# A change to a kernel

A Trainium2 kernel in raw Bass. Each change is traced through the code before it is run; then its result is given, and at the end why.

## The inputs

From the reference program:

~~~python
D_MODEL = 1024
BATCH = 1
SEQ = 256
DEPTH = 1
MIX_WIDTH = D_MODEL
MOBA_HEAD_DIM = 64
MOBA_WIDTH = MIX_WIDTH // 2
MOBA_HEADS = MOBA_WIDTH // MOBA_HEAD_DIM
MOBA_BLOCK = 256
MOBA_TOPK = 3
MOBA_Q_CHUNK = 64
GDN_HEAD_DIM = 128
GDN_WIDTH = MIX_WIDTH - MOBA_WIDTH
GDN_HEADS = GDN_WIDTH // GDN_HEAD_DIM
GDN_CONV = 4
GDN_CHUNK = 64
N_GROUPS = 4
EXPERTS_PER_GROUP = 8
EXPERT_TOPK = 2
EXPERT_FF = D_MODEL // 4
RMS_EPS = 1e-6
IN_SPLITS = (MOBA_WIDTH, MOBA_WIDTH, MOBA_WIDTH, 3 * GDN_WIDTH, GDN_WIDTH, GDN_HEADS, GDN_HEADS)
IN_PROJ_WIDTH = 3 * MOBA_WIDTH + 4 * GDN_WIDTH + 2 * GDN_HEADS
GRID_W = 64
CTX_LEN = 256
HEAD_DIM = 64
A_HEADS = 8
A_KV_HEADS = 2
A_WINDOW = 128
A_BLOCK = 128
B_HEADS = 8
NA_MAX_KH = 8
NA_KW = 16
NA_ROW_BLOCK = 2
A_WIDTH = A_HEADS * HEAD_DIM
A_KV_WIDTH = A_KV_HEADS * HEAD_DIM
B_WIDTH = B_HEADS * HEAD_DIM
MIX_WIDTH_2 = A_WIDTH + B_WIDTH
IN_COLS = A_WIDTH + 2 * A_KV_WIDTH + 3 * B_WIDTH
N_MOD = 6
ROPE_BASE = 10000.0
EPS = 1e-6
def setup_inputs(seed=0):
    out = dict(first_inputs(seed))
    for name, value in second_inputs(seed + 1).items():
        if name != "x":
            out[name + "_2"] = value
    return out
def setup_inputs(seed=0):
    import zlib
    import numpy as np
    out = dict(_drawn_inputs(seed))
    spreads = {}
    factors = {'gdn_norm': 3.549,
     'final_norm': 2.919,
     'b_mod_2': 3.455,
     'norm1_g_2': 6.725,
     'qn_a_2': 8.0,
     'kn_a_2': 8.0,
     'sink_a_2': 8.0,
     'qn_b_2': 8.0,
     'kn_b_2': 8.0,
     'rpb_b_2': 25.646,
     'on_a_2': 13.955,
     'on_b_2': 19.901,
     'norm2_g_2': 3.933}
    for name, (base, spread) in spreads.items():
        noise = np.random.default_rng([zlib.crc32(name.encode()), seed]).standard_normal(out[name].shape)
        drawn = base * np.exp(spread * noise) if base else spread * noise
        out[name] = __import__('jax').numpy.asarray(drawn.astype(out[name].dtype))
    for name, factor in factors.items():
        out[name] = (out[name] * factor).astype(out[name].dtype)
    return out
~~~

## The kernel

This version passes the check below. Parts that the changes do not touch are left out, as marked.

~~~python
from contextlib import ExitStack
import concourse.bass as bass
import numpy as np
from concourse import mybir
F32 = mybir.dt.float32
F32R = mybir.dt.float32r
I32 = mybir.dt.int32
ALU = mybir.AluOpType
ACT = mybir.ActivationFunctionType
AX = mybir.AxisListType.X
P = 128
T = 256
NB = T // P
D = 1024
KD = D // P
# ... lines 16 to 19 left out
MH, MD = 8, 64
# ... lines 21 to 24 left out
NG, EG, NE, FF = 4, 8, 32, 256
NR = NG + NE
SLOTS = 32
EPG = P // SLOTS
ROUNDS = T // SLOTS
PASSES = NE // EPG
GRID = 64
AH, BH, HD = 8, 8, 64
# ... lines 33 to 36 left out
SLOT = 2048
NS = 8
MU = 12
LEVELS = 7
PAIRS_A = (0, 5, 1, 4, 2, 7, 3, 6)
ROUTE_POWER = 4
# ... lines 43 to 49 stand in the diff
        full = np.zeros((P, a.shape[1]), np.float32)
        full[:a.shape[0]] = a
        at[name] = (sum(c.shape[1] for c in cols), a.shape[1])
# ... lines 53 to 68 left out
    put("slots", np.tile(np.tile(np.arange(SLOTS), EPG)[None], (P, 1)))
# ... lines 70 to 101 left out
def two_blocks(nc, consts, where, i, out):
    with ExitStack() as ctx:
        def sb(name, shape, dt=F32):
            return ctx.enter_context(nc.sbuf_tensor(name, shape, dt))
        def sem(name):
            return ctx.enter_context(nc.semaphore(name))
# ... lines 108 to 112 left out
        xres = sb("residual", [P, NB, D])
        parts, end = {}, 0
        with ExitStack() as place:
            for name, first, shape in (("hidden_parts", 2048, [P, 2, 2, 512]), ("unit_parts0", 8192, [P, 2, SLOT]),
                                       ("unit_parts1", 13824, [P, 2, SLOT]), ("column_parts", 17920, [P, 2, KD, T]),
                                       ("unit_parts2", 22016, [P, 2, SLOT])):
                if first > end:
                    place.enter_context(nc.sbuf_tensor(f"before_{name}", [P, first - end], F32))
# ... lines 121 to 126 left out
        modT = sb("mod_cols", [P, 48, 2])
# ... lines 128 to 135 left out
        def ar(a, *dims):
            n = int(np.prod(dims))
            v = arena[:, a:a + n]
            if len(dims) == 1:
                return v
            names = "abcd"[:len(dims)]
            return v.rearrange(f"p ({' '.join(names)}) -> p {' '.join(names)}", **dict(zip(names[1:], dims[1:])))
# ... lines 143 to 158 left out
        csil = ar(25380, KD, 32)
        rows = ar(25636, P)
# ... lines 161 to 167 stand in the diff
        Ysb = ar(14848, 2, 512)
# ... lines 169 to 180 stand in the diff
        oT, h3T = ar(0, KD, T), ar(0, KD, T)
        hnx = ar(4096, NB, D)
        xgain = ar(8192, NB, D)
# ... lines 184 to 186 left out
        kcaT, kcbT = ar(18688, 1, T), ar(18944, 4, T)
# ... lines 188 to 192 left out
        PSV = [ctx.enter_context(nc.psum_tensor(f"psv{n}", [P, 512], F32)) for n in range(3)]
        PSA = [ctx.enter_context(nc.psum_tensor(f"psa{n}", [P, 512], F32)) for n in range(3)]
        PSX = [ctx.enter_context(nc.psum_tensor(f"psx{n}", [P, 512], F32)) for n in range(2)]
        rpb_pad = nc.dram_tensor("rpb_pad", (BH, 1024), F32, kind="Internal").ap()
        out_sum_ready, out_sum_added = sem("out_sum_ready"), sem("out_sum_added")
        tokens_gained = sem("tokens_gained")
        route_gained, logits_ready = map(sem, ("route_gained", "logits_ready"))
        halves_scaled, parts_squared = sem("halves_scaled"), sem("parts_squared")
        s_ident, s_const, s_gain, s_gate, s_rows, s_small, s_wr = map(sem, ("s_ident", "s_const", "s_gain", "s_gate", "s_rows", "s_small", "s_wr"))
        s_x = [sem(f"s_x{b}") for b in range(NB)]
        s_ctx, s_fin_bc, s_ffn_bc, s_out = map(sem, ("s_ctx", "s_fin_bc", "s_ffn_bc", "s_out"))
        s_pad0, s_pad1, s_pad2, s_bias_rows, bias_done = map(sem, ("s_pad0", "s_pad1", "s_pad2", "s_bias_rows", "bias_done"))
        v_ready, v_free, a_ready, a_free = map(sem, ("v_ready", "v_free", "a_ready", "a_free"))
        mod_ready, mod_copied = sem("mod_ready"), sem("mod_copied")
        power_req, power_done, dve_chain, act_chain = map(sem, ("power_req", "power_done", "dve_chain", "act_chain"))
        moe_unit_used, moe_onehots_picked = sem("moe_unit_used"), sem("moe_onehots_picked")
        ctx_landed, ctx_ready, ctx_copied = map(sem, ("ctx_landed", "ctx_ready", "ctx_copied"))
# ... lines 210 to 215 stand in the diff
        log_decay_done, decay_rows_done, decay_exp_done, decay_arg_done, decay_done, csil_ready, csil_done, softplus_req, softplus_done = map(
            sem, ("log_decay_done", "decay_rows_done", "decay_exp_done", "decay_arg_done", "decay_done", "csil_ready", "csil_done", "softplus_req",
                  "softplus_done"))
        corner_zeroed = sem("corner_zeroed")
        level_masked, moba_values_done, moba_values_copied = map(sem, ("level_masked", "moba_values_done", "moba_values_copied"))
        moba_max_done, moba_exp_done, moba_probs_done, delta_out_done, first_block_done, attention_added = map(
            sem, ("moba_max_done", "moba_exp_done", "moba_probs_done", "delta_out_done", "first_block_done", "attention_added"))
        route_exp_req, route_exp_done, chosen_done, trips_ready = map(
            sem, ("route_exp_req", "route_exp_done", "chosen_done", "trips_ready"))
        moe_onehots_done, moe_tokens_ready, moe_tokens_copied, moe_scatter_ready, moe_scatter_copied, moe_gate_up_done, moe_silu_done, moe_hidden_done, moe_hidden_turned, moe_hidden_copied, moe_down_done, moe_down_copied, moe_sums_ready, moe_sums_added = map(
            sem, ("moe_onehots_done", "moe_tokens_ready", "moe_tokens_copied", "moe_scatter_ready", "moe_scatter_copied", "moe_gate_up_done", "moe_silu_done", "moe_hidden_done", "moe_hidden_turned", "moe_hidden_copied", "moe_down_done",
                  "moe_down_copied", "moe_sums_ready", "moe_sums_added"))
        scores2_done, exps2_done, turned2_done, probs2_copied, heads_squared = map(sem, ("scores2_done", "exps2_done", "turned2_done", "probs2_copied", "heads_squared"))
        upper_done, lower_done, columns_split = map(sem, ("upper_done", "lower_done", "columns_split"))
# ... lines 230 to 261 left out
        trips_i = sb("trips", [P, 2], I32)
# ... lines 263 to 265 left out
        def unit512(lst, w, c0, ncols=512):
            kk = SLOT // ncols
            for k0 in range(0, KD, kk):
                lst.append((ncols, w[k0 * P:(k0 + kk) * P, c0:c0 + ncols].rearrange("(k p) n -> p k n", p=P)))
        w_in = i["w_in"].rearrange("l d n -> (l d) n")
        w_mod = i["w_mod_2"].rearrange("l d n -> (l d) n")
        w_out = i["w_out"].rearrange("l d n -> (l d) n")
        for c0 in (1536, 2048, 2560):
            unit512(pre, w_in, c0)
        pre.append((8, w_in[:, 3584:3592].rearrange("(k p) n -> p k n", p=P)))
        for c0 in (1024, 0, 512, 3072):
# ... lines 277 to 281 left out
        w_in2 = i["w_in_2"].rearrange("l d n -> (l d) n")
# ... lines 283 to 285 left out
        def mod_part(n):
            return (mp if n < MOD_LAST else late_mp)[:, n % 2, :]
        out_banks = (PSA[0], PSA[1], PSA[2], PSX[0])
        def mview(n):
            return ring[:, mslot[n], :] if n < NS else xslot[:, n - NS, :]
# ... lines 291 to 296 stand in the diff
                up_half, pair = divmod(n, 4)
                src = (w_gate, w_up)[up_half][bass.ds(e0, EPG), :, :].rearrange("e (p k) f -> p e (k f)", k=KD)
                sp.dma_start(v, src[:, :, pair * 2 * FF:(pair + 1) * 2 * FF]).then_inc(expert_landed[n], 32)
            else:
                half, fc = divmod(n - KD, 2)
                src = w_down[bass.ds(e0, EPG), fc * P:(fc + 1) * P, half * 512:half * 512 + 512]
                sp.dma_start(v, src.rearrange("e p d -> p e d")).then_inc(expert_landed[n], 32)
        post = []
        w_out2 = i["w_out_2"].rearrange("l d n -> (l d) n")
# ... lines 306 to 315 stand in the diff
        for n in range(FP):
            unit512(post, wg2, n * 256, 256)
            unit512(post, wu2, n * 256, 256)
            post.append((D, wd2[n * 256:(n + 1) * 256, :].rearrange("(k p) n -> p k n", p=P)))
        def slot_view(n, ncols, src):
# ... lines 321 to 340 left out
        at = {}
        freed, freed2 = [], []
        @block.tensor
        def _(pe):
# ... lines 345 to 361 left out
            def unit(k=1):
                nonlocal nu
                got = []
                for _ in range(k):
                    pe.wait_ge(unit_landed[nu % NS], 16 * (nu // NS + 1))
                    ncols, src = pre[nu]
# ... lines 368 to 389 left out
            def keep_busy(bank, n):
                for _ in range(n):
                    pe.matmul(bank[0:32, 0:KD * 32], csil[:, 0, :], csil.rearrange("p k c -> p (k c)"), start=True, stop=True)
# ... lines 393 to 423 left out
            def mod_products(n, units, freed):
                if n == 0:
                    pe.wait_ge(csil_done, 1)
                bank = mod_bank
                if n > 0:
                    pe.wait_ge(mod_copied, n)
                for r in range(2):
                    for j in range(4):
                        k = 4 * r + j
                        mm = pe.matmul(bank[32 * j:32 * j + 32, :], csil[:, k, :], units[r][:, j, :],
                                       start=(r == 0), stop=(r == 1))
                mm.then_inc(mod_ready, 1)
                freed.extend([(mod_ready, n + 1)] * 2)
            def mod_sums(n):
                pe.wait_ge(mod_copied, n + 1)
                bank = v_bank()
                if n in MOD_GATES:
                    pe.matmul(bank[:], c("sumrow"), mod_part(n), start=True, stop=True).then_inc(v_ready, 1)
                else:
                    for cc in range(4):
                        mm = pe.matmul(bank[:, 2 * cc:2 * cc + 2], mod_part(n)[:, cc * P:(cc + 1) * P], c("sum2"),
                                       start=True, stop=True)
                    mm.then_inc(v_ready, 1)
                at["mod", n] = nv
# ... lines 448 to 659 left out
            for kp in range(2):
                turn_pair(xres, kp, v_bank()).then_inc(v_ready, 1)
# ... lines 662 to 667 left out
            for kp in range(2, 4):
                turn_pair(xres, kp, v_bank()).then_inc(v_ready, 1)
            for half in range(2):
                freed.extend([(out_sum_ready, 2 * half + 2)] * 2)
            mXT, mCT, mG, mHT, mY, mSc = PSA[0:2], PSV[0], PSV[1], PSV[2], (PSA[2], PSX[0]), (PSX[1], PSV[0])
            def ctx_a(b, k0, k1):
                for k in range(k0, k1):
                    mm = pe.matmul(mY[b][:, 0:256], hTc[:, k, b * P:(b + 1) * P], cw_ka[:, k, :],
# ... lines 676 to 685 stand in the diff
            turn_pair(hnc, 0, a_bank()).then_inc(a_ready, 1)
            turn_pair(hnc, 1, a_bank()).then_inc(a_ready, 1)
            pe.wait_ge(v_free, nv)
# ... lines 689 to 698 stand in the diff
            pe.matmul(bank[:, 0:NE], c("before"), sel[:, 0, :], start=True, stop=True)
            pe.matmul(bank[:, NE:2 * NE], c("ones"), sel[:, 0, :], start=True, stop=False)
            pe.matmul(bank[:, NE:2 * NE], c("before"), sel[:, 1, :], start=False, stop=True).then_inc(v_ready, 1)
            bank = v_bank()
            pe.matmul(bank[:, 0:NE], c("ones"), sel[:, 0, :], start=True, stop=False)
            pe.matmul(bank[:, 0:NE], c("ones"), sel[:, 1, :], start=False, stop=True).then_inc(v_ready, 1)
            pe.wait_ge(rows_normed, 3)
            def turn_weights(t):
                pe.wait_ge(moe_onehots_done, t + 1)
                for b in range(NB):
                    mm = pe.transpose(mCT[:, b * P:(b + 1) * P], PdC[:, b, :, :].rearrange("p e s -> p (e s)"), ident)
                mm.then_inc(moe_scatter_ready, 1)
            def expert_pass(t, first=False):
# ... lines 712 to 718 stand in the diff
                        for b in range(NB):
                            mm = pe.matmul(mXT[half][:, kk * P:(kk + 1) * P], h2[:, b, k * P:(k + 1) * P],
                                           Pd[:, b, :, :].rearrange("p e s -> p (e s)"), start=(b == 0), stop=(b == 1))
                    mm.then_inc(moe_tokens_ready, 1)
                if first:
                    pe.wait_ge(v_free, nv)
                else:
# ... lines 726 to 758 stand in the diff
                for half in range(2):
                    for fc in range(2):
                        n = KD + 2 * half + fc
                        pe.wait_ge(expert_landed[n], 32 * t + 32)
# ... lines 763 to 768 left out
                for half in range(2):
                    pe.wait_ge(moe_down_copied, 2 * t + 1 + half)
# ... lines 771 to 775 left out
            expert_pass(0, first=True)
            pe.wait_ge(trips_ready, 1)
# ... lines 778 to 792 stand in the diff
                at["t", b] = nv, na
            for n, (k, ncols) in enumerate(((1, 256), (2, 512), (2, 512), (2, 512), (2, 512))):
                units = [unit2(nu2 + m) for m in range(k)]
                for b in range(NB):
# ... lines 797 to 800 left out
                    for kk in range(KD):
                        mm = pe.matmul(bank[:, 0:ncols], hTx[:, kk, b * P:(b + 1) * P], units[kk // (KD // k)][:, kk % (KD // k), :],
# ... lines 803 to 810 stand in the diff
                for cp in range(0, len(heads), 2):
                    bank = v_bank()
                    for m, cc in enumerate(heads[cp:cp + 2]):
# ... lines 814 to 819 stand in the diff
            turn_heads(lambda b, cc: cA[:, b, 0:128], [0])
            pe.wait_ge(qk2_normed, 3)
# ... lines 822 to 827 stand in the diff
            turn_heads(lambda b, cc: pB[:, b, cc * P:(cc + 1) * P], [0, 1, 2, 3])
            pe.wait_ge(v_free, nv)
            pe.wait_ge(a_free, na)
            SB = at["SB"] = (PSA[na % 3], PSA[(na + 2) % 3], PSA[(na + 1) % 3], PSV[2])
# ... lines 832 to 871 left out
            def values2(p):
                steps = []
                for n in (2 * p, 2 * p + 1):
# ... lines 875 to 878 left out
                    r0, c0 = HD * (h % 2), P * (h // 2)
# ... lines 880 to 1000 left out
        def _(sp):
# ... lines 1002 to 1004 left out
            def stream(first, end):
                for n in range(first, end):
                    ncols, src = pre[n]
# ... lines 1008 to 1027 left out
            sp.dma_start(head4[:, 0, :], v("A_log").broadcast_to((P, 4))).then_inc(s_small, 16)
            sp.dma_start(head4[:, 1, :], v("dt_bias").broadcast_to((P, 4))).then_inc(s_small, 16)
            for n, name in enumerate(("qn_a_2", "kn_a_2", "qn_b_2", "kn_b_2")):
                sp.dma_start(qkn[:, n, :], v(name).broadcast_to((P, HD))).then_inc(s_small, 16)
            sp.dma_start(sink[:], v("sink_a_2").broadcast_to((P, AH))).then_inc(s_small, 16)
            for which in range(2):
                c0 = (2 + 3 * which) * D
                sp.dma_start(gbc[:, which, :], v("b_mod_2")[:, c0:c0 + D].broadcast_to((P, D))).then_inc(s_gate, 16)
# ... lines 1036 to 1038 left out
            stream(4, early)
            sp.wait_ge(a_ready, at["z"])
            load_expert_unit(sp, 9, 0)
# ... lines 1042 to 1060 stand in the diff
                elif n in (KD + 1, KD + 3):
                    sp.wait_ge(moe_down_done, 2 * t - 1 if n == KD + 1 else 2 * t)
                else:
# ... lines 1064 to 1074 stand in the diff
            with sp.Fori(2, trips) as t:
                sp.reg_mov(first_expert, (t & (PASSES - 1)) * EPG)
                e0 = sp.snap(first_expert, min_val=0, max_val=NE - EPG)
                sp.reg_mov(first_column, (t & (PASSES - 1)) * CTX_W + CTX_C0)
                c0 = sp.snap(first_column, min_val=CTX_C0, max_val=CTX_C0 + (PASSES - 1) * CTX_W)
                for n in range(MU):
                    expert_slot_free(n, t)
# ... lines 1082 to 1093 stand in the diff
                b, half = divmod(m, 2)
                sp.wait_ge(result_done, m + 1)
                sp.dma_start(out[0, b * P:(b + 1) * P, half * 512:half * 512 + 512],
                             xres[:, b, half * 512:half * 512 + 512]).then_inc(s_out, 16)
            sp.wait_ge(s_out, 16 * 2 * NB)
        @block.scalar
        def _(act):
            na = 0
            nch = 0
            def link(ins):
                nonlocal nch
                nch += 1
                ins.then_inc(act_chain, 1)
                act.wait_ge(act_chain, nch)
# ... lines 1108 to 1114 left out
            def squares(src, dst):
                for b in range(NB):
                    act.activation(dst[:, b, :], src[:, b, :], ACT.Square, accum_out=ss[:, b:b + 1]).then_inc(squares_done, 1)
            def turned(dst, scale=None, shift=None, pairs=(1, 3)):
# ... lines 1119 to 1177 left out
            def x_mod(n):
                act.wait_ge(mod_ready, n + 1)
                if n >= 2:
                    act.wait_ge(v_ready, at["mod", n - 2])
                act.activation(mod_part(n), mod_bank[:], ACT.Copy).then_inc(mod_copied, 1)
# ... lines 1183 to 1233 left out
            act.wait_ge(v_ready, at["S"])
            act.dma_start(ffn_bc, v("ffn_norm").broadcast_to((P, D))).then_inc(s_ffn_bc, 16)
            for n in MOD_DELTA[1:]:
                x_mod(n)
            act.wait_ge(v_ready, at["delta"])
            act.dma_start(hnc[:], v("ctx_2").rearrange("a (b p) d -> p (a b) d", p=P)).then_inc(s_ctx, 16)
            act.wait_ge(s_ctx, 16)
# ... lines 1241 to 1248 stand in the diff
            for b in range(NB):
                ins = act.activation(h2[:, b, :], h2[:, b, :], ACT.Copy, scale=rstd[:, b:b + 1])
                if b == 0:
                    turned(hTc, modA[:, 1, :], modT[:, 0:KD, 1], pairs=range(2, KD // 2))
            ins.then_inc(rows_normed, 1)
            def a_out(dsts):
                for dst in dsts:
                    bank = a_take()
                    act.activation(dst, bank[:, 0:dst.shape[1]], ACT.Copy).then_inc(a_free, 1)
            act.wait_ge(s_pad2, 16)
# ... lines 1259 to 1264 stand in the diff
                for half in range(2):
                    act.wait_ge(moe_tokens_ready, 2 * t + 1 + half)
                    act.activation(XT[:, 4 * half:4 * half + 4, :], mXT[half][:].rearrange("p (k s) -> p k s", k=4),
                                   ACT.Copy).then_inc(moe_tokens_copied, 1)
                def weights_out():
                    act.wait_ge(moe_scatter_ready, t + 1)
                    act.activation(CT[:], mCT[:, 0:NB * P], ACT.Copy).then_inc(moe_scatter_copied, 1)
                if not first:
                    act.wait_ge(moe_sums_ready, 4 * t)
                    weights_out()
                    act.wait_ge(moe_hidden_done, t)
# ... lines 1276 to 1284 stand in the diff
                    act.activation(Ysb[:, half, :], mY[half][:], ACT.Copy).then_inc(moe_down_copied, 1)
                for n in range(2 * NB):
                    half, b = divmod(n, NB)
                    act.wait_ge(parts_squared, 4 * t + n + 2)
                    act.wait_ge(moe_sums_added, 4 * t + n + 1)
                    act.activation(xjunk, xres[:, b, half * 512:half * 512 + 512], ACT.Square, accum_out=part_ss[:, n:n + 1])
                    act.wait_ge(halves_scaled, 4 * t + n + 1)
                    act.activation(xgt[:, n % 2, :], xgt[:, n % 2, :], ACT.Square,
                                   accum_out=part_ss[:, 4 + n:5 + n]).then_inc(parts_squared, 1)
            act.sem_inc(parts_squared, 2)
            expert_pass(0, first=True)
            act.wait_ge(trips_ready, 1)
            trips = value_trips(act)
            with act.Fori(1, trips) as t:
                expert_pass(t)
            act.wait_ge(moe_sums_added, 4 * trips)
            def turned_block(dst, b, scale, shift=None):
                bank = a_take()
                for kk in range(4):
                    k = 4 + kk
                    d_, b_ = dst[:, k, b * P:(b + 1) * P], bank[:, kk * P:(kk + 1) * P]
                    if shift is None:
                        ins = act.activation(d_, b_, ACT.Copy, scale=scale[:, k:k + 1])
# ... lines 1308 to 1315 stand in the diff
                for r2 in range(2):
                    for odd in range(2):
                        src = bass.AP(tensor=rpb_pad.tensor, offset=(7 - 2 * b - r2) * GRID + 1024 * odd,
# ... lines 1319 to 1321 left out
                        act.dma_start(heads, src).then_inc(s_bias_rows, 16)
            act.wait_ge(first_block_done, NB)
            a_out([pA[:, b, 512:768] for b in range(NB)])
            for b in range(NB):
                bank = a_take()
# ... lines 1327 to 1332 stand in the diff
                    act.wait_ge(values2_copied, k - 1)
                act.activation(sqo[:, k % 2, :, :], PSX[k % 2][:].rearrange("p (c t) -> p c t", c=4),
                               ACT.Square).then_inc(heads_squared, 1)
            def exps2(n):
                SB = at["SB"]
# ... lines 1338 to 1385 left out
        def _(dve):
            nv = nch = nrs = nsq = 0
            vec = nc.vector
            def link(ins):
                nonlocal nch
                nch += 1
                ins.then_inc(dve_chain, 1)
                dve.wait_ge(dve_chain, nch)
# ... lines 1394 to 1405 left out
            def turned(dst, scale=None, shift=None):
# ... lines 1407 to 1496 left out
            def mod_cols(n):
                bank = v_take()
                if n in MOD_GATES:
                    which, half = n // 10, n % 2
                    dve.wait_ge(s_gate, 32)
                    gv = gbc[:, which, half * 512:half * 512 + 512]
                    vec.tensor_tensor(gv, gv, bank[:], ALU.add).then_inc(v_free, 1)
                else:
                    vec.tensor_tensor(modT[:, 4 * n:4 * n + 4, :], bank[:, 0:8].rearrange("p (k r) -> p k r", k=4),
                                      bcol[:, 4 * n:4 * n + 4].unsqueeze(2).broadcast_to((P, 4, 2)),
                                      ALU.add).then_inc(v_free, 1)
# ... lines 1508 to 1532 left out
            def level_w(n):
# ... lines 1534 to 1540 left out
                dst = Xc if n == 0 else Wc
# ... lines 1542 to 1665 left out
            f1, f2, wi, oh2, comb = f(346, NB), f(348, NB), f(350, NB, EG), f(366, NB, EG), f(382, NB, NG, EG)
            pos, cmax = f(446, NB, NE), f(510, 1)
# ... lines 1668 to 1710 left out
            slots = c("slots").rearrange("p (e s) -> p e s", e=EPG).unsqueeze(1).broadcast_to((P, NB, EPG, SLOTS))
# ... lines 1712 to 1728 left out
            link(vec.tensor_tensor(oh2[:], s8[:], oh1[:], ALU.subtract))
            link(vec.tensor_tensor(wi[:], oh1[:], over(f1, EG), ALU.mult))
# ... lines 1731 to 1762 stand in the diff
                        dve.wait_ge(moe_sums_ready, 4 * t + n + 1)
                        if n > 0 or not first:
                            dve.wait_ge(moe_sums_added, 4 * t + n)
                        xv = xres[:, b, half * 512:half * 512 + 512]
                        vec.tensor_tensor(xv, xv, mSc[b][:], ALU.add).then_inc(moe_sums_added, 1)
                        dve.wait_ge(moe_sums_added, 4 * t + n + 1)
                        dve.wait_ge(parts_squared, 4 * t + n + 1)
                        vec.tensor_tensor(xgt[:, n % 2, :], xv, fin_bc[:, half * 512:half * 512 + 512],
# ... lines 1771 to 1782 stand in the diff
                for k in range(4):
                    d_, b_ = dst[:, k, b * P:(b + 1) * P], bank[:, k * P:(k + 1) * P]
                    if shift is None:
# ... lines 1786 to 1790 left out
            dve.wait_ge(parts_squared, 4 * trips + 2)
# ... lines 1792 to 1795 left out
            vec.scalar_tensor_tensor(both_rstd[:, 2:4], both_rstd[:, 0:2], EPS, both_ss[:, 2:4],
                                     ALU.mult, ALU.add).then_inc(power_req, 1)
            nrs += 1
            link(vec.tensor_tensor(xgain[:, 1, :], xres[:, 1, :], fin_bc, ALU.mult))
            dve.wait_ge(power_done, nrs)
            for b in range(NB):
# ... lines 1802 to 1808 stand in the diff
            dve.wait_ge(first_block_done, NB)
            dve.wait_ge(v_free, nv)
# ... lines 1811 to 1853 left out
            dve.wait_ge(ctx_a_copied, NB)
            dve.wait_ge(ctx_copied, trips)
# ... lines 1856 to 1860 left out
            dve.wait_ge(qk2_normed, 4)
            qk_norm([cB[:, b, 0:512] for b in range(NB)], None, 3, False)
# ... lines 1863 to 1868 stand in the diff
                    vec.tensor_copy(dst[:, cp:cp + w_, :],
                                    bank[:, 0:w_ * T].rearrange("p (k t) -> p k t", k=w_)).then_inc(v_free, 1)
# ... lines 1871 to 1900 left out
            def max2(n):
# ... lines 1902 to 1904 left out
                src = at["SB"][n % 4][:]
# ... lines 1906 to 2058 left out
~~~

## The check

Each version is built for the chip and then run in the instruction-level simulator with its race detector on. The run must end, and the outputs must be finite and agree with the reference within bounds. A version can fail by a data race, a semaphore race, a deadlock, NaN or inf, wrong values, a read of memory that it has not written, or a refusal by the build. The simulator fills memory that was never written with NaN and refuses most reads of bytes that still belong to an earlier tile. The race detector takes semaphore waits and drains, with what follows from them, as order. Queue order serves between TensorE's matmuls and transposes, except in the row-tile case below; on another engine it does not order a compute instruction's write after an earlier compute instruction's read, whatever the distance. It also counts as data races, when nothing orders them, two engines on one PSUM bank and 32-partition quadrant, reads included; two matmuls from different row tiles of one tiling mode into one bank and quadrant; and two Pool instructions in which different Q7 cores both read or both write the same 16 partitions, the cores being counted from each operand's start partition. A wait on an engine's compute instruction covers its earlier compute instructions. Most reads of SBUF or PSUM bytes last written under another tensor's name are refused, padding included.

## Change 1, to the kernel above

~~~diff
--- before.py
+++ after.py
@@ -43,7 +43,7 @@
 HEAD_POWERS = (12, 13)
 MOD_LEVELS, MOD_DELTA, MOD_LAST = (0, 1, 2, 3, 4, 5, 6, 7), (8, 9, 10), 11
 MOD_GATES = (4, 5, 10, 11)
-CTX_C0, CTX_W, CTX_EARLY = 1280, 128, 6
+CTX_C0, CTX_W = 1280, 128
 def constants():
     cols, at = [], {}
     def put(name, a):
@@ -161,7 +161,7 @@
         padr = ar(25764, 1024)
         gbc = ar(26788, 2, D)
         xslot = ar(0, 4, SLOT)
-        h2, xT = ar(8192, NB, D), ar(10240, KD, T)
+        h2, xT = ar(8192, NB, D), ar(20004, KD, T)
         XT = ar(12288, KD, P)
         sg, hid, hidT, CT = ar(13312, FF), ar(13568, FF), ar(13824, FF), ar(14080, NB * P)
         Pd, PdC = ar(14336, NB, EPG, SLOTS), ar(14592, NB, EPG, SLOTS)
@@ -169,12 +169,14 @@
         posall, comball = ar(15872, NB, ROUNDS * NE), ar(16384, NB, ROUNDS * NE)
         ffn_bc, fin_bc = ar(16896, D), ar(17920, D)
         rt = ar(18944, 1024)
-        sqc = ar(14372, NB, D)
+        sqc, sqx = ar(8192, NB, D), ar(22180, NB, D)
         xgt, xjunk = ar(25764, 2, 512), ar(24740, 512)
         hnc, hTc = ar(12288, NB, D), ar(22180, KD, T)
         cA = ar(24228, NB, 256)
         cB = ar(20004, NB, 1024)
-        cw, cw_ka = ar(10240, KD, CTX_W), ar(20004, KD, 256)
+        cw, cw_ka = ar(16896, KD, CTX_W), ar(10240, KD, 256)
+        first_places = {5: (ar(14848, 2, 512), ar(15872, 2, 512)), 6: (ar(20004, 2, 512), ar(21028, 2, 512)),
+                        7: (ar(13312, 2, 512), ar(25636, 2, 512))}
         hTx = ar(0, KD, T)
         E2, PT2 = ar(24740, 4, 512), ar(22052, 4, 512)
         sqo, sqs = ar(4096, 2, 4, P), ar(5120, 4, P)
@@ -210,6 +212,7 @@
         ctx_a_landed, ctx_a_ready, ctx_a_copied = map(sem, ("ctx_a_landed", "ctx_a_ready", "ctx_a_copied"))
         unit_landed = [sem(f"unit_landed{n}") for n in range(NS)]
         expert_landed = [sem(f"expert_landed{n}") for n in range(MU)]
+        first_landed = {n: sem(f"first_landed{n}") for n in first_places}
         unit2_landed = [sem(f"unit2_landed{n}") for n in range(NS)]
         squares_done, rows_normed, pad_done, silu_done, conv_done, qk_squares_done, qk_normed = map(
             sem, ("squares_done", "rows_normed", "pad_done", "silu_done", "conv_done", "qk_squares_done", "qk_normed"))
@@ -291,6 +294,14 @@
         w_gate = i["w_gate"].rearrange("l g e d f -> (l g e) d f")
         w_up = i["w_up"].rearrange("l g e d f -> (l g e) d f")
         w_down = i["w_down"].rearrange("l g e f d -> (l g e) f d")
+        def first_view(n, e):
+            if n in first_places:
+                return first_places[n][e // 2][:, e % 2, :]
+            return mview(n)[:, e * 512:e * 512 + 512]
+        def load_first_place(sp, n):
+            src = w_up[0:EPG].rearrange("e (p k) f -> p e (k f)", k=KD)
+            for m in range(2):
+                sp.dma_start(first_places[n][m], src[:, 2 * m:2 * m + 2, (n - 4) * 2 * FF:(n - 3) * 2 * FF]).then_inc(first_landed[n], 16)
         def load_expert_unit(sp, n, e0):
             v = mview(n).rearrange("p (e n) -> p e n", e=EPG)
             if n < KD:
@@ -306,10 +317,10 @@
         wg2 = i["w_gate_2"].rearrange("l d n -> (l d) n")
         wu2 = i["w_up_2"].rearrange("l d n -> (l d) n")
         wd2 = i["w_down_2"].rearrange("l d n -> (l d) n")
-        unit512(post, w_mod, MOD_LAST * 512)
         unit512(post, w_in2, 512, 256)
         for c0 in (0, 1280, 768, 1792):
             unit512(post, w_in2, c0)
+        unit512(post, w_mod, MOD_LAST * 512)
         for n in range(2):
             unit512(post, w_out2, n * 512)
         FP = FFN // 256
@@ -676,10 +687,10 @@
                                    start=(k == 0), stop=(k == KD - 1))
                 if k1 == KD:
                     mm.then_inc(ctx_a_ready, 1)
-            def ctx_b():
+            def ctx_b(bank):
                 for b in range(NB):
                     for k in range(KD):
-                        mm = pe.matmul(mXT[0][:, b * CTX_W:(b + 1) * CTX_W], hTc[:, k, b * P:(b + 1) * P], cw[:, k, :],
+                        mm = pe.matmul(bank[:, b * CTX_W:(b + 1) * CTX_W], hTc[:, k, b * P:(b + 1) * P], cw[:, k, :],
                                        start=(k == 0), stop=(k == KD - 1))
                 mm.then_inc(ctx_ready, 1)
             pe.wait_ge(rows_normed, 2)
@@ -689,10 +700,11 @@
             route(4, KD)
             turn_pair(hnc, 2, a_bank()).then_inc(a_ready, 1)
             turn_pair(hnc, 3, a_bank()).then_inc(a_ready, 1)
+            at["context turned"] = na
             pe.wait_ge(a_free, na)
             pe.wait_ge(ctx_a_landed, 16)
             pe.wait_ge(out_sum_added, 2 * NB)
-            ctx_a(0, 0, CTX_EARLY)
+            ctx_a(0, 0, KD)
             sel = rt[:, 0:NB * NE].rearrange("p (b e) -> p b e", b=NB)
             pe.wait_ge(chosen_done, 1)
             bank = v_bank()
@@ -712,7 +724,6 @@
                 pe.wait_ge(moe_onehots_picked, t + 1)
                 if not first:
                     pe.wait_ge(moe_tokens_copied, 2 * t)
-                    pe.wait_ge(ctx_copied, t)
                 for half in range(2):
                     for kk in range(4):
                         k = 4 * half + kk
@@ -726,33 +737,32 @@
                     pe.wait_ge(moe_sums_added, 4 * t)
                     turn_weights(t)
                     pe.wait_ge(moe_tokens_copied, 2 * t + 1)
-                    pe.wait_ge(ctx_landed, 16 * t + 16)
-                    ctx_b()
+                    pe.wait_ge(ctx_landed, 16 * t)
+                    ctx_b(mXT[0])
                     pe.wait_ge(moe_hidden_done, t)
                 pe.wait_ge(moe_tokens_copied, 2 * t + 2)
                 for n in range(KD):
-                    pe.wait_ge(expert_landed[n], 32 * t + 32)
-                    w = mview(n).rearrange("p (e n) -> p e n", e=EPG)
+                    if first and n in first_places:
+                        pe.wait_ge(first_landed[n], 32)
+                    else:
+                        pe.wait_ge(expert_landed[n], 32 * t if n in first_places else 32 * t + 32)
                     up_half, pair = divmod(n, 4)
                     f0 = up_half * FF
                     for kk in range(2):
                         for e in range(EPG):
+                            w = first_view(n, e) if first else mview(n)[:, e * 512:e * 512 + 512]
                             mm = pe.matmul(mG[32 * e:32 * e + 32, f0:f0 + FF], XT[:, 2 * pair + kk, 32 * e:32 * e + 32],
-                                           w[:, e, kk * FF:(kk + 1) * FF],
+                                           w[:, kk * FF:(kk + 1) * FF],
                                            start=(pair == 0 and kk == 0), stop=(pair == 3 and kk == 1))
                     mm.then_inc(moe_unit_used if n < KD - 1 else moe_gate_up_done, 1)
                 if first:
-                    ctx_a(0, CTX_EARLY, KD)
-                    ctx_a(1, 0, KD)
-                    pe.wait_ge(ctx_landed, 16)
-                    ctx_b()
                     turn_weights(0)
                 pe.wait_ge(moe_hidden_done, t + 1)
                 for fc in range(2):
                     mm = pe.transpose(mHT[:, fc * P:(fc + 1) * P], hid[:, fc * P:(fc + 1) * P], ident)
                 mm.then_inc(moe_hidden_turned, 1)
                 if first:
-                    pe.wait_ge(ctx_a_copied, NB)
+                    pe.wait_ge(ctx_a_copied, 1)
                 else:
                     pe.wait_ge(moe_down_copied, 2 * t)
                 pe.wait_ge(moe_hidden_copied, t + 1)
@@ -778,15 +788,16 @@
             trips = value_trips(pe)
             with pe.Fori(1, trips) as t:
                 expert_pass(t)
+            pe.wait_ge(moe_down_copied, 2 * trips)
+            ctx_a(1, 0, KD)
             pe.wait_ge(moe_sums_added, 4 * trips)
-            pe.wait_ge(ctx_copied, trips)
+            pe.wait_ge(ctx_landed, 16 * trips)
+            ctx_b(PSX[1])
             def unit2(n):
                 pe.wait_ge(unit2_landed[n % NS], 16 * (n // NS + 1))
                 ncols, src = post[n]
                 return slot_view(NPRE + n, ncols, src)
-            mod_products(MOD_LAST, [unit2(0), unit2(1)], freed2)
-            nu2 = 2
-            keep_busy(PSX[0], 8)
+            nu2 = 0
             for b in range(NB):
                 pe.wait_ge(rows_normed, 4 + b)
                 turn_block(hnx, b)
@@ -803,8 +814,6 @@
                                        start=(kk == 0), stop=(kk == KD - 1))
                     mm.then_inc(a_ready, 1)
                     at["proj2", n, b] = na
-                if n == 0:
-                    mod_sums(MOD_LAST)
                 nu2 += k
                 freed2.extend([(a_ready, na)] * k)
             def turn_heads(src_of, heads):
@@ -814,6 +823,9 @@
                         for b in range(NB):
                             mm = pe.transpose(bank[:, m * T + b * P:m * T + b * P + P], src_of(b, cc), ident)
                     mm.then_inc(v_ready, 1)
+            pe.wait_ge(ctx_copied, trips)
+            mod_products(MOD_LAST, [unit2(nu2), unit2(nu2 + 1)], freed2)
+            nu2 += 2
             pe.wait_ge(qk2_normed, 1)
             turn_heads(lambda b, cc: pA[:, b, 512:640], [0])
             pe.wait_ge(qk2_normed, 2)
@@ -822,6 +834,7 @@
             turn_heads(lambda b, cc: pA[:, b, cc * P:(cc + 1) * P], [0, 1, 2, 3])
             pe.wait_ge(qk2_normed, 4)
             turn_heads(lambda b, cc: pB[:, b, 512 + cc * P:512 + (cc + 1) * P], [0, 1, 2, 3])
+            mod_sums(MOD_LAST)
             pe.wait_ge(qk2_normed, 5)
             turn_heads(lambda b, cc: cB[:, b, cc * P:(cc + 1) * P], [0, 1, 2, 3])
             pe.wait_ge(qk2_normed, 6)
@@ -1042,19 +1055,31 @@
             stream(early, NPRE - 4)
             sp.wait_ge(v_ready, at["scores"])
             load_expert_unit(sp, 10, 0)
-            sp.wait_ge(moba_values_done, MH)
-            sp.dma_start(cw_ka, w_in2[:, 512:768].rearrange("(k p) n -> p k n", p=P)).then_inc(ctx_a_landed, 16)
             stream(NPRE - 4, NPRE)
             sp.wait_ge(delta_out_done, 1)
             load_expert_unit(sp, 8, 0)
             load_expert_unit(sp, 11, 0)
+            sp.dma_start(cw_ka, w_in2[:, 512:768].rearrange("(k p) n -> p k n", p=P)).then_inc(ctx_a_landed, 16)
             def ctx_columns(c0):
                 return w_in2[:, bass.ds(c0, CTX_W)].rearrange("(k p) n -> p k n", p=P)
-            for n in range(NS):
+            def ring_place_free(n):
                 sp.wait_ge(*freed[NPRE - NS + n])
+            for n in range(4):
+                ring_place_free(n)
                 load_expert_unit(sp, n, 0)
+            sp.wait_ge(v_ready, at["delta"])
+            sp.wait_ge(delta_out_done, 1)
+            load_first_place(sp, 5)
+            ring_place_free(4)
+            load_expert_unit(sp, 4, 0)
             sp.wait_ge(logits_ready, 1)
-            sp.dma_start(cw, ctx_columns(CTX_C0)).then_inc(ctx_landed, 16)
+            load_first_place(sp, 6)
+            sp.wait_ge(a_ready, at["context turned"])
+            sp.wait_ge(s_pad2, 16)
+            load_first_place(sp, 7)
+            for n in first_places:
+                ring_place_free(n)
+                load_expert_unit(sp, n, EPG)
             def expert_slot_free(n, t):
                 if n == KD - 1:
                     sp.wait_ge(moe_gate_up_done, t)
@@ -1064,11 +1089,11 @@
                     k = n + 1 if n < KD else (8 if n == KD else 9)
                     sp.wait_ge(moe_unit_used, 9 * t + (k - 9))
             for n in range(MU):
-                if n == KD:
-                    sp.wait_ge(ctx_ready, 1)
+                if n == 3:
                     sp.dma_start(cw, ctx_columns(CTX_C0 + CTX_W)).then_inc(ctx_landed, 16)
-                expert_slot_free(n, 1)
-                load_expert_unit(sp, n, EPG)
+                if n not in first_places:
+                    expert_slot_free(n, 1)
+                    load_expert_unit(sp, n, EPG)
             sp.wait_ge(trips_ready, 1)
             trips = value_trips(sp)
             first_expert, first_column = sp.alloc_register("first_expert"), sp.alloc_register("first_column")
@@ -1082,12 +1107,12 @@
                     load_expert_unit(sp, n, e0)
                     if n == 3:
                         sp.dma_start(cw, ctx_columns(c0)).then_inc(ctx_landed, 16)
+            sp.wait_ge(moe_gate_up_done, trips)
+            sp.dma_start(cw, ctx_columns(CTX_C0)).then_inc(ctx_landed, 16)
             for n, (ncols, src) in enumerate(post):
                 if n - NS >= len(freed2):
                     return
-                if n < NS:
-                    sp.wait_ge(moe_gate_up_done, trips)
-                else:
+                if n >= NS:
                     sp.wait_ge(*freed2[n - NS])
                 sp.dma_start(slot_view(NPRE + n, ncols, src), src).then_inc(unit2_landed[n % NS], 16)
             for m in range(2 * NB):
@@ -1241,8 +1266,9 @@
             for b in range(NB):
                 act.activation(sqc[:, b, :], hnc[:, b, :], ACT.Square, accum_out=ss5[:, b:b + 1]).then_inc(squares_done, 1)
             act.wait_ge(out_sum_added, 2 * NB)
-            squares(xres, sqc)
+            squares(xres, sqx)
             act.dma_start(fin_bc, v("final_norm").unsqueeze(0).broadcast_to((P, D))).then_inc(s_fin_bc, 16)
+            act.wait_ge(squares_done, 6)
             turned(hTc, modA[:, 1, :], modT[:, 0:KD, 1], pairs=range(2))
             act.wait_ge(tokens_gained, 1)
             act.wait_ge(power_done, ROUTE_POWER)
@@ -1259,6 +1285,9 @@
             act.wait_ge(route_exp_req, 1)
             act.activation(rt[:, 136:146], rt[:, 136:146], ACT.Exp).then_inc(route_exp_done, 1)
             mXT, mCT, mG, mHT, mY = PSA[0:2], PSV[0], PSV[1], PSV[2], (PSA[2], PSX[0])
+            def context_out(b):
+                act.wait_ge(ctx_a_ready, b + 1)
+                act.activation(cA[:, b, :], mY[b][:, 0:256], ACT.Copy).then_inc(ctx_a_copied, 1)
             def expert_pass(t, first=False):
                 if not first:
                     act.wait_ge(moe_gate_up_done, t)
@@ -1276,9 +1305,7 @@
                 act.wait_ge(moe_gate_up_done, t + 1)
                 act.activation(sg[:], mG[:, 0:FF], ACT.Silu).then_inc(moe_silu_done, 1)
                 if first:
-                    for b in range(NB):
-                        act.wait_ge(ctx_a_ready, b + 1)
-                        act.activation(cA[:, b, :], mY[b][:, 0:256], ACT.Copy).then_inc(ctx_a_copied, 1)
+                    context_out(0)
                     weights_out()
                 for half in range(2):
                     act.wait_ge(moe_down_done, 2 * t + 1 + half)
@@ -1308,8 +1335,7 @@
                     else:
                         ins = act.activation(d_, b_, ACT.Identity, scale=scale[:, k:k + 1], bias=shift[:, k:k + 1])
                 ins.then_inc(a_free, 1)
-            act.wait_ge(parts_squared, 4 * trips + 2)
-            x_mod(MOD_LAST)
+            context_out(1)
             for b in range(NB):
                 turned_block(hTx, b, modA[:, 0, :], modT[:, 0:KD, 0])
             for b in range(NB):
@@ -1327,6 +1353,8 @@
                 act.activation(pA[:, b, 0:512].rearrange("p (c v d) -> p v c d", c=4, v=2),
                                bank[:].rearrange("p (v c d) -> p v c d", c=4, v=2), ACT.Copy).then_inc(a_free, 1)
             a_out([pB[:, b, c0:c0 + 512] for c0 in (512, 0, 1024) for b in range(NB)])
+            act.wait_ge(parts_squared, 4 * trips + 2)
+            x_mod(MOD_LAST)
             def head_squares(k):
                 act.wait_ge(values2_done, 8 * (k + 1))
                 if k >= 2:
@@ -1731,32 +1759,26 @@
             link(vec.tensor_tensor(oh2[:], oh2[:], over(f2, EG), ALU.mult))
             link(vec.tensor_tensor(wi[:], wi[:], oh2[:], ALU.add))
             link(vec.tensor_tensor(comb[:], g4, wi.unsqueeze(2).broadcast_to((P, NB, NG, EG)), ALU.mult))
-            for r in range(ROUNDS):
-                vec.tensor_scalar(posall[:, :, r * NE:(r + 1) * NE], pos[:], -1.0 - SLOTS * r, None, ALU.add)
-                ins = vec.tensor_copy(comball[:, :, r * NE:(r + 1) * NE], comb.rearrange("p b g e -> p b (g e)"))
-            link(ins)
+            combs = comb.rearrange("p b g e -> p b (g e)")
             mG, mHT, mSc = PSV[1], PSV[2], (PSX[1], PSV[0])
-            def expert_pass(t, c0, first=False):
-                def columns_out():
-                    dve.wait_ge(ctx_ready, t + 1)
-                    vec.tensor_copy(cB[:, :, bass.ds(c0, CTX_W)],
-                                    PSA[0][:, 0:NB * CTX_W].rearrange("p (b n) -> p b n", b=NB)).then_inc(ctx_copied, 1)
-                if not first:
-                    dve.wait_ge(moe_scatter_ready, t)
-                    now = posall[:, :, bass.ds(t * EPG, EPG)].unsqueeze(3).broadcast_to((P, NB, EPG, SLOTS))
-                    vec.tensor_tensor(Pd[:], now, slots, ALU.is_equal).then_inc(moe_onehots_picked, 1)
-                weight = comball[:, :, bass.ds(t * EPG, EPG)].unsqueeze(3).broadcast_to((P, NB, EPG, SLOTS))
+            def onehots(t, ready):
+                now = posall[:, :, bass.ds(t * EPG, EPG)].unsqueeze(3).broadcast_to((P, NB, EPG, SLOTS))
+                dve.wait_ge(moe_scatter_ready, ready)
+                vec.tensor_tensor(Pd[:], now, slots, ALU.is_equal).then_inc(moe_onehots_picked, 1)
+            def weighted(v, t):
                 dve.wait_ge(moe_onehots_picked, t + 1)
-                vec.tensor_tensor(PdC[:], weight, Pd[:], ALU.mult).then_inc(moe_onehots_done, 1)
-                if not first:
-                    columns_out()
+                vec.tensor_tensor(PdC[:], v.unsqueeze(3).broadcast_to((P, NB, EPG, SLOTS)), Pd[:],
+                                  ALU.mult).then_inc(moe_onehots_done, 1)
+            def columns_out(bank, c0, n):
+                dve.wait_ge(ctx_ready, n)
+                vec.tensor_copy(cB[:, :, bass.ds(c0, CTX_W)],
+                                bank[:, 0:NB * CTX_W].rearrange("p (b n) -> p b n", b=NB)).then_inc(ctx_copied, 1)
+            def hidden_out(t):
                 dve.wait_ge(moe_silu_done, t + 1)
                 vec.tensor_tensor(hid[:], sg[:], mG[:, FF:2 * FF], ALU.mult).then_inc(moe_hidden_done, 1)
-                if first:
-                    dve.wait_ge(ctx_a_ready, NB)
-                    columns_out()
                 dve.wait_ge(moe_hidden_turned, t + 1)
                 vec.tensor_copy(hidT[:], mHT[:, 0:FF]).then_inc(moe_hidden_copied, 1)
+            def sums(t, first=False):
                 for half in range(2):
                     for b in range(NB):
                         n = 2 * half + b
@@ -1771,12 +1793,26 @@
                                           ALU.mult).then_inc(halves_scaled, 1)
             dve.wait_ge(s_fin_bc, 16)
             dve.wait_ge(s_pad2, 16)
-            expert_pass(0, 0, first=True)
+            weighted(combs[:, :, 0:EPG], 0)
+            hidden_out(0)
+            for r in range(ROUNDS):
+                vec.tensor_scalar(posall[:, :, r * NE:(r + 1) * NE], pos[:], -1.0 - SLOTS * r, None, ALU.add)
+                ins = vec.tensor_copy(comball[:, :, r * NE:(r + 1) * NE], combs)
+            link(ins)
+            onehots(1, 1)
+            sums(0, first=True)
             trips = value_trips(dve)
-            first_column = dve.alloc_register("first_column")
+            first_column, next_pass = dve.alloc_register("first_column"), dve.alloc_register("next_pass")
             with dve.Fori(1, trips) as t:
                 dve.reg_mov(first_column, (t & (PASSES - 1)) * CTX_W)
-                expert_pass(t, dve.snap(first_column, min_val=0, max_val=(PASSES - 1) * CTX_W))
+                c0 = dve.snap(first_column, min_val=0, max_val=(PASSES - 1) * CTX_W)
+                dve.reg_mov(next_pass, (t + 1) & (PASSES * ROUNDS - 1))
+                following = dve.snap(next_pass, min_val=0, max_val=PASSES * ROUNDS - 1)
+                weighted(comball[:, :, bass.ds(t * EPG, EPG)], t)
+                columns_out(PSA[0], c0, t)
+                hidden_out(t)
+                onehots(following, t + 1)
+                sums(t)
             dve.wait_ge(moe_sums_added, 4 * trips)
             def turned_block(dst, b, scale, shift=None):
                 bank = v_take()
@@ -1802,7 +1838,7 @@
                 vec.tensor_scalar(hnx[:, b, :], xgain[:, b, :], both_rstd[:, 2 + b:3 + b], None, ALU.mult).then_inc(rows_normed, 1)
             for b in range(NB):
                 turned_block(hTx, b, modA[:, 0, :], modT[:, 0:KD, 0])
-            mod_cols(MOD_LAST)
+            columns_out(PSX[1], 0, trips)
             for b in range(NB):
                 vec.tensor_scalar(xres[:, b, :], xgain[:, b, :], both_rstd[:, b:b + 1], None,
                                   ALU.mult).then_inc(first_block_done, 1)
@@ -1863,6 +1899,8 @@
             dve.wait_ge(qk2_normed, 5)
             qk_norm([pB[:, b, 0:512] for b in range(NB)], [at["proj2", 3, b] for b in range(NB)], 2, False, 0.125)
             for dst, chunks in ((kaT, 1), (kcaT, 1), (qaT, 4), (kbT, 4), (kcbT, 4), (qbT, 4)):
+                if dst is kcbT:
+                    mod_cols(MOD_LAST)
                 for cp in range(0, chunks, 2):
                     w_ = min(2, chunks - cp)
                     bank = v_take()
~~~

### Trace

1. The diff, in order.
 - CTX_EARLY goes. xT moves to 20004..22052. sqc moves to 8192..10240; new sqx is 22180..24228. cw moves to 16896..17920, cw_ka to 10240..12288.
 - first_places gives units 5, 6 and 7 other bytes in pass 0, with semaphores first_landed5..7.
 - first_view and load_first_place are added; the MOD_LAST units move behind nine w_in2 units in post.
 - PE: ctx_b takes a bank; ctx_a(0) runs whole and early; the ctx_copied wait in a pass goes; ctx_a(1) and a last ctx_b(PSX[1]) follow the loop; mod_products and mod_sums of MOD_LAST come later.
 - SP: the load order and cw loads change.
 - ACT: sqx, a squares_done wait of 6, context_out, a later x_mod.
 - DVE: the pass is split; posall/comball are built after hidden_out(0); onehots for the next pass come before sums; mod_cols moves before kcbT.

2. First-place shapes. `src[:, 2*m:2*m+2, (n-4)*512:(n-3)*512]` is [P,2,512], as is each place. For n=5, up_half=1 and pair=1, so columns 512..1024 are right. Expert e=3 reads place 1, row 1. Two DMAs of 16 meet the wait of 32 at the full count.

3. Place 5 covers 14848..16896: Ysb, posall and comball. Could DVE write posall while PE still reads unit 5? posall is now written after `hidden_out(0)`, which waits moe_silu_done 1, and ACT's Silu waits moe_gate_up_done 1. Ysb is written later still. The earlier tenants of these bytes stand in omitted lines; SP waits for v_ready at delta and delta_out_done.

4. Place 6 is xT's bytes; SP waits logits_ready. cB shares them and is first written in pass 1, after ctx_ready 1. Place 7 is 13312..14336 (end of hnc; sg, hid, hidT, CT) and 25636..26660 (rows, padr, xgt). SP waits for the context transposes and s_pad2. sg and CT are written by ACT behind gate_up_done 1, hid and xgt by DVE behind silu_done. csil ends at 25636, so it stays intact.

5. Expert counts for units 5..7. Pass 0 uses first_landed. The EPG load adds 32 behind `ring_place_free(n)`; PE waits 32*t, 32 at t=1. The Fori loads for t=2 make 64, and PE waits 64. For unit 5 at t=2 the slot wait is moe_unit_used 15, which is pass 1's sixth unit (9+6). Units 0..4 keep 32t+32. Counts agree through the last trip.

6. cw counts. The load for pass 1 comes at n==3, behind moe_unit_used 3; PE waits ctx_landed 16*1. For t=2 it follows moe_unit_used 9*2-5=13, pass 1's fourth unit, after that pass's ctx_b. The final load follows moe_gate_up_done trips, after the last in-loop ctx_b. Loads number trips-1 plus 1, matching `16 * trips`. Columns 1..7 come in passes 1..7 and column 0 at the end. ffn_bc lies under cw; pass 0's use of unit 2 follows rows_normed 3, hence tokens_gained, hence ffn_bc's reading.

7. Does ctx_a(0,0,KD) read hTc before its last columns exist? PE first waits `a_free, na` with all four context pairs turned; ACT frees each after its hTc writes, pairs 2 and 3 included. ACT needs only a_ready increments already issued there. Bank PSA[2] is freed by `context_out(0)` before the down matmuls, through ctx_a_copied 1. Bank PSX[0] needs out_sum_added, which PE waited for.

8. Removed wait: `pe.wait_ge(ctx_copied, t)` guarded PSA[0] against DVE's column copy. In iteration t-1 DVE runs columns_out, hidden_out, then onehots, which brings moe_onehots_picked to t+1. PE waits for t+1 before its token matmuls, and a wait on an engine's compute instruction covers its earlier compute instructions. For t=2: columns_out(1), then picked=3, then PE. The guard survives under another name.

9. Pd and PdC. onehots(t+1) waits moe_scatter_ready t+1, given after PE's tokens of pass t and its transposes of PdC. That transpose waited moe_onehots_done t+1, so DVE's own read of Pd is over. weighted(t) overwrites PdC behind scatter_ready t. The final onehots takes index trips & 63; 63*4+4=256, the end of posall's 256 columns. link(ins) covers posall and comball before use.

10. Can the new order deadlock? In pass 1 PE needs picked 2, which DVE gives after scatter_ready 1, from turn_weights(0). PE's sums_added 4 comes from sums(0), whose matmuls PE issues in pass 0. weighted(1) precedes turn_weights(1), and ctx_ready 1 comes before hidden_done 1+1 is needed. No cycle shows.

11. After the loop. ctx_a(1) writes PSX[0] behind moe_down_copied 2*trips. ctx_b writes PSX[1] behind moe_sums_added 4*trips, covering mSc[0]. DVE waits ctx_ready trips: trips-1 in the loop plus 1. mod_products waits ctx_copied trips. mod_bank's definition is left out, but a PSX[1] choice is covered by that wait.

12. Post units: 1+2*4=9 projection units, then indices 9 and 10 for mod; unit 8 needs freed2[0], units 9 and 10 need freed2[1] and [2], all given by projections. nu2 ends at 11 as before. PE's v banks run ka, kca, qa, kb, mod, kcb, qb; DVE takes them in that order. x_mod follows the projection copies on ACT, so mod_copied 12 can be met. E2 overlays csil, but PE issues the scores only behind `pe.wait_ge(v_free, nv)`, which covers qbT's copies, turned later.

13. Does sqc at 8192 collide with h2 or older tenants? The h2 gain and the first-block layout are omitted. sqc's writes end at squares_done 4, and DVE needs ss5 to norm the context, though its place relative to the gain is not printed. sqx lies under hTc; ACT's wait for squares_done 6 orders them. Six fits two input rows, two context, two residual; the first two stand in omitted lines.

14. Weighing: no printed line yields a fault. The riskiest new access is PSA[0] rewritten without ctx_copied, closed by `pe.wait_ge(moe_onehots_picked, t + 1)` behind columns_out. What remains is early writing at 8192..12288 and 14848..16896 over unseen first-block data, and csil's longer life; if one fails, a data race is likeliest. The forecast is a pass.

Verdict before the run: it passes the check (chance of passing: 73 in 100).

### Result

The version passed the check. It also gave the right result on a Trainium2 chip.

## Why change 1 passed

A near version failed with a semaphore race:

~~~text
SemaphoreRace: PE (I-1242) waits for semaphore $157 expert_landed6 >= 32, which can be met by SP (I-3553) (incremented it to 16), SP (I-3554) (incremented it to 32) and also by SP (I-3562) (incremented it to 64): on hardware the wait may pass after either.
~~~

From that version to this one:

~~~diff
--- before.py
+++ after.py
@@ -213,4 +213,5 @@
         unit_landed = [sem(f"unit_landed{n}") for n in range(NS)]
         expert_landed = [sem(f"expert_landed{n}") for n in range(MU)]
+        first_landed = {n: sem(f"first_landed{n}") for n in first_places}
         unit2_landed = [sem(f"unit2_landed{n}") for n in range(NS)]
         squares_done, rows_normed, pad_done, silu_done, conv_done, qk_squares_done, qk_normed = map(
@@ -301,5 +302,5 @@
             src = w_up[0:EPG].rearrange("e (p k) f -> p e (k f)", k=KD)
             for m in range(2):
-                sp.dma_start(first_places[n][m], src[:, 2 * m:2 * m + 2, (n - 4) * 2 * FF:(n - 3) * 2 * FF]).then_inc(expert_landed[n], 16)
+                sp.dma_start(first_places[n][m], src[:, 2 * m:2 * m + 2, (n - 4) * 2 * FF:(n - 3) * 2 * FF]).then_inc(first_landed[n], 16)
         def load_expert_unit(sp, n, e0):
             v = mview(n).rearrange("p (e n) -> p e n", e=EPG)
@@ -724,5 +725,4 @@
                 if not first:
                     pe.wait_ge(moe_tokens_copied, 2 * t)
-                    pe.wait_ge(ctx_copied, t)
                 for half in range(2):
                     for kk in range(4):
@@ -743,5 +743,8 @@
                 pe.wait_ge(moe_tokens_copied, 2 * t + 2)
                 for n in range(KD):
-                    pe.wait_ge(expert_landed[n], 32 * t + 32)
+                    if first and n in first_places:
+                        pe.wait_ge(first_landed[n], 32)
+                    else:
+                        pe.wait_ge(expert_landed[n], 32 * t if n in first_places else 32 * t + 32)
                     up_half, pair = divmod(n, 4)
                     f0 = up_half * FF
~~~

The likeliest break is units 5, 6 and 7. SP loads them twice early: `load_first_place` fills other bytes for pass 0, and `load_expert_unit(sp, n, EPG)` then fills the ring place for pass 1. That second load waits only for `ring_place_free(n)`, which is the first block's use, and never for pass 0's matmuls.

In the near version both kinds of load incremented `expert_landed[n]`. PE's pass 0 wait of 32 could be met by the two 16s of the first place or by the later load. The message names I-3553, I-3554 and I-3562 on `expert_landed6`; by their values they are likely the two halves and the EPG load. The Trainium skill's page on DMA gives the rule: DMAs in flight that share a semaphore can fill a count before the earlier data has landed.

Here `.then_inc(first_landed[n], 16)` and `pe.wait_ge(first_landed[n], 32)` separate the counts. `expert_landed[n]` then starts with pass 1, hence `32 * t`. The load for pass 2 waits for pass 1's use, for unit 5 `moe_unit_used` 15.

The near version also kept `pe.wait_ge(ctx_copied, t)`. With the first `ctx_b` now inside pass 1 and behind that wait, it would likely hang at t=1 (not run). `moe_onehots_picked` protects PSA[0] instead.

The trace in hindsight. The forecast was right. Steps 5 and 8 decided it. Step 5 recounts correctly but never asks whether the EPG load can land before both PE's pass 0 wait and the first place's loads, the very hazard that `first_landed` removes. Step 8 finds the guard that replaces `ctx_copied`, but not that the old count would block pass 1.

Step 7 is false in "ACT needs only a_ready increments already issued there": before the second half of hTc, ACT also waits for squares_done 6, `tokens_gained` 1 and `power_done` at `ROUTE_POWER`, 4.

Steps 3, 11 and 13 rested partly on left-out lines: earlier tenants of the places, `mod_bank`, and the gain into h2. The result settles those doubts for the runs made.

To carry over. When a change preloads a unit into a second place while the next load of the same unit waits neither for the first use nor for the first load to land, check that the two loads do not increment one semaphore, and recount each later wait from its own first increment.
